# A change to a kernel

A Trainium2 kernel in Tile. Each change is traced through the code before it is run; then its result is given, and at the end why.

## The inputs

From the reference program:

~~~python
D_MODEL = 1024
BATCH = 1
SEQ = 256
DEPTH = 4
N_MIXERS = 3
HEAD_DIM = 64
N_HEADS = 12
MIX_WIDTH = N_HEADS * HEAD_DIM
N_MEM = 256
N_MEM_HEADS = 4
MEM_WIDTH = N_MEM_HEADS * HEAD_DIM
ROPE_DIM = HEAD_DIM // 4
ROPE_THETA = 500000.0
POS_OFFSET_RANGE = 8192
IDX_HEADS = 8
IDX_DIM = 64
TOPK_MAX = 256
QBLOCK_A = 64
DIL_PAIRS = ((128, 1), (512, 4), (2048, 16))
B_GROUP_HEADS = 4
B_V_DIM = MIX_WIDTH // B_GROUP_HEADS
MOBA_BLOCK = 256
MOBA_TOPK = 3
QBLOCK_C = 16
D_FF = -(-8 * D_MODEL // (3 * 256)) * 256
ALPHA = (2 * DEPTH) ** 0.25
BETA = (8 * DEPTH) ** -0.25
LN_EPS = 1e-5
WIDTH_A = 3 * MIX_WIDTH + IDX_HEADS * IDX_DIM + IDX_HEADS + IDX_DIM + MEM_WIDTH
WIDTH_BC = 3 * MIX_WIDTH + MEM_WIDTH
DEPTH_2 = 2
RW_HEADS = 8
RW_HEAD = 64
RW_DIM = RW_HEADS * RW_HEAD
RW_LORA_W = 64
RW_LORA_A = 64
RW_LORA_G = 128
RW_SPLITS = [RW_DIM, 2 * RW_DIM, 3 * RW_DIM, 3 * RW_DIM + RW_LORA_W,
             3 * RW_DIM + RW_LORA_W + RW_LORA_A]
SG_GROUPS = 4
SG_CHUNK = 128
def setup_inputs(seed=0):
    out = dict(first_inputs(seed))
    for name, value in second_inputs(seed + 1).items():
        if name != "x":
            out[name + "_2"] = value
    return out
def setup_inputs(seed=0):
    import zlib
    import numpy as np
    out = dict(_drawn_inputs(seed))
    spreads = {}
    factors = {'mem_ln_g': 8.0,
     'mem_ln_b': 5.239,
     'idx_kn_g': 6.04,
     'idx_kn_b': 8.0,
     'rw_w2_2': 8.0,
     'rw_a0_2': 2.786,
     'rw_k_k_2': 6.945,
     'rw_k_a_2': 4.851,
     'rw_gn_g_2': 8.0,
     'rw_gn_b_2': 8.0,
     'sg_ln_g_2': 8.0,
     'sg_ln_b_2': 8.0,
     'mla_q_norm_2': 8.0,
     'mla_kv_norm_2': 8.0,
     'moe_b_group_2': 8.0,
     'moe_b_expert_2': 8.0}
    for name, (base, spread) in spreads.items():
        noise = np.random.default_rng([zlib.crc32(name.encode()), seed]).standard_normal(out[name].shape)
        drawn = base * np.exp(spread * noise) if base else spread * noise
        out[name] = jnp.asarray(drawn.astype(out[name].dtype))
    for name, factor in factors.items():
        out[name] = (out[name] * factor).astype(out[name].dtype)
    return out
~~~

## The kernel

This version passes the check below. Parts that the changes do not touch are left out, as marked.

~~~python
import itertools
import math
from contextlib import ExitStack, nullcontext
import numpy as np
import concourse.bass as bass
import concourse.tile as tile
from concourse import mybir
from concourse._compat import with_exitstack
from concourse.masks import make_identity
F32 = mybir.dt.float32
F32R = mybir.dt.float32r
I32 = mybir.dt.int32
U8 = mybir.dt.uint8
AF = mybir.ActivationFunctionType
OP = mybir.AluOpType
AX = mybir.AxisListType
PSUM = bass.MemoryType.PSUM
D = 1024
NT = 2
# ... lines 20 to 29 left out
class K:
    def __init__(self, ctx, tc):
# ... lines 32 to 34 left out
        self.sb = ctx.enter_context(tc.tile_pool(name="sb", bufs=2))
        self.ps = ctx.enter_context(tc.tile_pool(name="ps", bufs=2, space=PSUM))
# ... lines 37 to 40 left out
        return self.ps.tile(list(shape), F32, tag="mm", name="mm", bufs=4)
    def at(self, shape=(128, 512)):
        return self.ps.tile(list(shape), F32, tag="at", name="at", bufs=2)
    def tp(self, shape=(128, 512)):
        return self.ps.tile(list(shape), F32, tag="tp", name="tp", bufs=2)
    def w2(self, shape=(128, 512), dt=F32):
        return self.sb.tile(list(shape), dt, tag="w2", name="w2", bufs=NW2)
    def sm(self, n, dt=F32, tag="sm", bufs=8, pad=16, pool=None):
        return (pool or self.sb).tile([128, n], dt, tag=tag, name=tag, bufs=bufs, padded_shape=[128, pad])
# ... lines 50 to 60 left out
    def bcast_row(self, ap, n, tag, bufs, pool=None):
# ... lines 62 to 71 left out
    def rsqrt(self, out, var, eps, **kw):
        nc = self.nc
        n = out.shape[-1]
        kw = kw or dict(tag="rq", pad=4)
        v = self.sm(n, **kw)
        nc.vector.tensor_scalar(v, var, eps, None, op0=OP.add)
        y = self.sm(n, **kw)
        nc.vector.tensor_scalar(y.bitcast(I32), v.bitcast(I32), -0.5, RSQRT_MAGIC, op0=OP.mult, op1=OP.add)
        nc.vector.tensor_scalar(v, v, -0.5, None, op0=OP.mult)
        for it in range(3):
            a = self.sm(n, **kw)
            if n == 1:
                nc.vector.scalar_tensor_tensor(a, y, v, y, op0=OP.mult, op1=OP.mult)
            else:
                nc.vector.tensor_tensor(a, y, y, op=OP.mult)
                nc.vector.tensor_tensor(a, a, v, op=OP.mult)
            y2 = out if it == 2 else self.sm(n, **kw)
            nc.vector.scalar_tensor_tensor(y2, a, 1.5, y, op0=OP.add, op1=OP.mult)
            y = y2
        return out
    def stats(self, x, n):
        nc = self.nc
        k = max(1, n // 512)
        st = self.sb.tile([128, k, 6], F32, tag="bst", name="bst", bufs=4, padded_shape=[128, 2, 6])
        for i in range(k):
            nc.vector.bn_stats(st[:, i, :], x[:, i * (n // k):(i + 1) * (n // k)])
        mv = self.sm(2, tag="mv", bufs=4, pad=4)
        nc.vector.bn_aggr(mv, st)
        return mv
    def xT(self):
        return (self.sb.tile([128, 8, 256], F32R, tag="xh", name="xh", bufs=2),
                self.sb.tile([128, 8, 256], F32R, tag="xl", name="xl", bufs=2))
    def pair(self, pool, tag):
        return [pool.tile([128, 8, 256], F32R, tag=tag + n, name=tag + n, bufs=1) for n in "hl"]
    def transposed(self, x, t, xT):
        hi, lo = xT
        ts = slice(t * 128, t * 128 + 128)
# ... lines 109 to 114 left out
    def split(self, hi, lo, p):
# ... lines 116 to 119 left out
        self.nc.vector.tensor_tensor(lo, p, hi.bitcast(F32), op=OP.subtract)
    def norm_affine(self, out, y, mv, g, b, eps, n=D):
        nc = self.nc
        rs = self.sm(1, tag="lnrs", bufs=4, pad=4)
        self.rsqrt(rs, mv[:, 1:2], eps)
        for i in range(2):
            s = slice(i * n // 2, (i + 1) * n // 2)
            src = y[i] if isinstance(y, list) else y[:, s]
            nc.vector.scalar_tensor_tensor(out[:, s], src, mv[:, 0:1], g[:, s], op0=OP.subtract, op1=OP.mult)
            last = nc.vector.scalar_tensor_tensor(out[:, s], out[:, s], rs, b[:, s], op0=OP.mult, op1=OP.add)
        return last
    def ln_stats(self):
        return self.sb.tile([128, 2, 6], F32, tag="bst", name="bst", bufs=4, padded_shape=[128, 2, 6])
    def ln_half(self, y, ps, alpha, i, st):
        s = slice(i * 512, i * 512 + 512)
        self.nc.vector.scalar_tensor_tensor(y[:, s], y[:, s], alpha, ps[i], op0=OP.mult, op1=OP.add)
        self.nc.vector.bn_stats(st[:, i, :], y[:, s])
    def ln_end(self, y, st, g, b, eps=1e-5, src=None):
        mv = self.sm(2, tag="mv", bufs=4, pad=4)
        self.nc.vector.bn_aggr(mv, st)
        self.load["dve"] += 5500
        return self.norm_affine(y, src or y, mv, g, b, eps)
    def post(self, xs, ps, alpha, g, b, xT=None):
        last = None
        for t in range(NT):
            with self.tc.issue_after(last.ins) if t else nullcontext():
                st = self.ln_stats()
                for i in range(2):
                    self.ln_half(xs[t], ps[t], alpha, i, st)
                last = self.ln_end(xs[t], st, g, b)
# ... lines 150 to 152 left out
    def row_x(self):
        return self.sb.tile([128, D], F32, tag="x", name="x", bufs=2)
# ... lines 155 to 161 left out
        return [p.tile([128, WCOLS], F32R, tag=tag, name=tag, bufs=self.wcount[p]) for tag in ("wh", "wl")]
    def lag(self, kcs, n):
        return min(kcs, max(1, (len(self.wslots) - SPARE) * WCOLS // n))
    def lagged(self, kcs, n):
        lag = self.lag(kcs, n)
        for k in range(kcs + lag):
            if k < kcs:
                yield 0, k
            if k >= lag:
                yield 1, k - lag
    def raw(self):
        return self.sb.tile([128, 2048], F32, tag="raw", name="raw", bufs=NRAW)
    def unit(self, pieces, kn):
        nc = self.nc
        raw = self.raw()
# ... lines 177 to 186 left out
        for k0 in range(0, kn, step):
            k1 = min(kn, k0 + step)
            for c in range(0, ntot, wide):
# ... lines 190 to 194 left out
                (nc.vector if on_dve else nc.gpsimd).tensor_tensor(lo, src, hi.bitcast(F32), op=OP.subtract)
# ... lines 196 to 201 left out
    def mac(self, p, x, t, kc, w, cols, first, last):
# ... lines 203 to 207 left out
        nc.tensor.matmul(p, xh, hi[:, a:b], start=first, stop=False)
        nc.tensor.matmul(p, xl, hi[:, a:b], start=False, stop=False)
        nc.tensor.matmul(p, xh, lo[:, a:b], start=False, stop=last)
    def proj(self, x, w, cols, sink, kdim=D):
# ... lines 212 to 223 left out
    def projT(self, x, w, cols, sink):
        nc = self.nc
        for c0 in cols:
            p = self.mm((128, 2, 256))
            ws = self.unit([w[:, c0:c0 + 256]], 8)
            for f in range(2):
                for kc in range(8):
                    wh, wl = ws[kc][0]
                    fs = slice(f * 128, f * 128 + 128)
# ... lines 233 to 236 left out
    def proj_full(self, x, w, kdim, first=0):
        ps = {t: [self.mm() for _ in range(2)] for t in range(NT)}
        kcs = kdim // 128
        at = lambda k: (k + first) % kcs
# ... lines 241 to 243 left out
        for t, k in self.lagged(kcs, 1024):
            if k == len(ws):
                n = min(2, kcs - k)
                ws += self.unit([w[at(k) * 128:(at(k) + n) * 128, :]], n)
# ... lines 248 to 250 left out
            for h in range(2):
                self.mac(ps[t][h], x, t, at(k), ws[k], (512 * h, 512 * h + 512), k == 0, k == kcs - 1)
        for h in range(2):
            for k in tail:
                self.mac(ps[1][h], x, 1, at(k), ws[k], (512 * h, 512 * h + 512), k == 0, k == kcs - 1)
# ... lines 256 to 264 left out
class First(K):
# ... lines 266 to 302 left out
    def sin_reduced(self, out, ang, off):
# ... lines 304 to 307 left out
        nc.vector.tensor_scalar(k, k, 12582912.0, 12582912.0, op0=OP.add, op1=OP.subtract)
# ... lines 309 to 319 left out
    def rope(self, v, t):
# ... lines 321 to 323 left out
        bc = lambda j: self.cs[:, t, j, None, None, :].to_broadcast([128, nh, 2, 8])
# ... lines 325 to 328 left out
        nc.vector.tensor_tensor(h[:, :, 0, :], a[:, :, 0, :], b[:, :, 1, :], op=OP.subtract)
# ... lines 330 to 341 left out
    def softmax_T(self, t, heads, mask, W, scale=SCALE):
        nc = self.nc
        n = len(heads)
        p = self.at((128, 512 // W, W))
        s = self.s_tile()[:, :512].rearrange("p (j w) -> p j w", w=W)
        mx = self.sm(n, tag="amx", pad=4)
        for j, (q, k) in enumerate(heads):
# ... lines 349 to 352 left out
        nm = self.sm(n, tag="anm", pad=4)
        nc.vector.tensor_scalar(nm, mx, -scale, None, op0=OP.mult)
        sums = self.sm(n, tag="asums", pad=4)
# ... lines 356 to 358 left out
        rs = self.sm(n, tag="ars", pad=4)
        nc.vector.reciprocal(rs, sums)
        for j in range(n):
            nc.vector.tensor_scalar(s[:, j, :], s[:, j, :], rs[:, j:j + 1], None, op0=OP.mult)
# ... lines 363 to 366 left out
        tp = self.tp((128, 4, 128))
# ... lines 368 to 379 left out
    def attn_plain(self, t, qkT, vt, mask, mixT):
# ... lines 381 to 385 left out
        for b0 in range(0, 12, 8):
            oT = self.mm((128, 4, 128))
            hmax = min(12, b0 + 8)
            for h0 in range(b0, hmax, 2 * per):
                for par in range(2):
                    hs = list(range(h0 + par, min(hmax, h0 + 2 * per), 2))
                    r = slice(64 * par, 64 * par + 64)
                    PT = self.softmax_T(t, [(qkT[r, h // 2, t * 128:(t + 1) * 128], qkT[r, 6 + h // 2, 0:W]) for h in hs],
                                        mask, W)
                    for j, h in enumerate(hs):
# ... lines 396 to 399 left out
            ts = slice(t * 128, t * 128 + 128)
            self.split(mixT[0][:, c0:c0 + n, ts], mixT[1][:, c0:c0 + n, ts], oT[:, :n, :])
    def attn_dilated(self, t, qkT, vt, mixT):
# ... lines 403 to 405 left out
        for h in range(4):
            heads = []
            for g in range(3):
                hh = 4 * g + h
                r = slice(64 * (hh % 2), 64 * (hh % 2) + 64)
                heads.append((qkT[r, hh // 2, t * 128:(t + 1) * 128], qkT[r, 6 + hh // 2, 0:W]))
            s = self.s_tile()[:, :3 * W].rearrange("p (g w) -> p g w", g=3)
            mx = self.sm(3, tag="amx", pad=4)
            per = 512 // W
            p = None
            for g, (q, k) in enumerate(heads):
                if g % per == 0:
                    p = self.at((128, per, W))
# ... lines 419 to 421 left out
            nm = self.sm(1, tag="anm", pad=4)
            nc.vector.tensor_reduce(nm, mx, axis=AX.X, op=OP.max, negate=True)
            nc.vector.tensor_scalar(nm, nm, SCALE, None, op0=OP.mult)
            sm = self.sm(1, tag="asums", pad=4)
            nc.scalar.activation(out=s, in_=s, func=AF.Exp, bias=nm, scale=SCALE, accum_out=sm)
            rs = self.sm(1, tag="ars", pad=4)
            nc.vector.reciprocal(rs, sm)
# ... lines 429 to 431 left out
            nc.vector.tensor_scalar(P, P, rs, None, op0=OP.mult)
# ... lines 433 to 440 left out
            for a in range(0, 192, 64):
                ch, ro = divmod(r0 + a, 128)
# ... lines 443 to 445 left out
            if h % 2 == 1:
                c0 = 3 * (h // 2)
                ts = slice(t * 128, t * 128 + 128)
                self.split(mixT[0][:, c0:c0 + 3, ts], mixT[1][:, c0:c0 + 3, ts], oT[:, 0:3, :])
    def attn_mem(self, t, qmT, mkT, mv, mixT):
        nc = self.nc
        oT = self.mm((128, 4, 128))
        for par in range(2):
            r = slice(64 * par, 64 * par + 64)
            p = self.at((128, 2, 256))
# ... lines 456 to 460 left out
            for j in range(2):
                h = 2 * j + par
                for kt in range(2):
                    nc.tensor.matmul(oT[r, j, :], mv[:, kt, h * 64:h * 64 + 64], PT[:, 2 * j + kt, :],
                                     start=(kt == 0), stop=(kt == 1))
        ts = slice(t * 128, t * 128 + 128)
        self.split(mixT[0][:, 6:8, ts], mixT[1][:, 6:8, ts], oT[:, 0:2, :])
    def softmax_full(self, P, p, scale):
        nc = self.nc
        nm = self.sm(2, tag="anm", pad=4)
        nc.vector.tensor_reduce(nm, p, axis=AX.X, op=OP.max, negate=True)
        nc.vector.tensor_scalar(nm, nm, scale, None, op0=OP.mult)
        sums = self.sm(2, tag="asums", pad=4)
# ... lines 474 to 476 left out
        rs = self.sm(2, tag="ars", pad=4)
        nc.vector.reciprocal(rs, sums)
        for j in range(2):
            nc.vector.tensor_scalar(P[:, j, :], P[:, j, :], rs[:, j:j + 1], None, op0=OP.mult)
    def mem_setup(self, ms):
        A = self.A
        g = self.bcast_row(A["mem_ln_g"], D, "gb", 2)
        b = self.bcast_row(A["mem_ln_b"], D, "gb", 2)
        self.memT = self.pair(self.s1, "mem")
        for t, m in enumerate(ms):
            mv = self.stats(m, D)
            self.norm_affine(m, m, mv, g, b, 1e-5)
            self.transposed(m, t, self.memT)
    def mem_kv(self, i):
        mkT = self.s1.tile([128, 2, 256], F32, tag="mkT", name="mkT", bufs=1)
        mv = self.s1.tile([128, 2, 256], F32, tag="mv", name="mv", bufs=1)
        def sink(chunk, ps):
            for t in range(2):
                k = self.w2((128, 256))
                self.evac(k, ps[t][:, 0:256], 256)
                self.evac(mv[:, t, :], ps[t][:, 256:512], 256)
                self.qk_transposed(mkT, k, t, [0, 128])
        self.proj(self.memT, self.A["w_mem_kv"][i], [[(0, 512)]], sink)
        return mkT, mv
# ... lines 501 to 503 left out
    def layer_body(self, i, xs, xT):
# ... lines 505 to 508 left out
        A = self.A
        kind, j = i % 3, i // 3
        if i:
            mkT, mv = self.mem_kv(i)
# ... lines 513 to 522 left out
        def heads(dst, ps, t, o0):
            c = self.w2()
            self.evac(c, ps[t])
            self.rope(c.rearrange("p (h d) -> p h d", d=64), t)
            self.qk_transposed(dst, c, t, [0, 128, 256, 384], o0)
        def sink_qkv(chunk, ps):
            c0 = chunk[0][0]
            for t in range(NT):
                if c0 < 1536:
                    heads(qkT, ps, t, c0 // 128)
# ... lines 533 to 540 left out
        if kind == 0:
            kng = self.bcast_row(A["idx_kn_g"][j], 64, "kn", 2)
            knb = self.bcast_row(A["idx_kn_b"][j], 64, "kn", 2)
            def sink_idx(chunk, ps):
                for t in range(NT):
                    if chunk[0][0] == 2304:
                        heads(smT, ps, t, 0)
# ... lines 548 to 553 left out
                    rs = self.sm(1, tag="lnrs", bufs=4, pad=4)
                    self.rsqrt(rs, mvv[:, 1:2], 1e-5)
                    kn = c[:, 0:64]
                    nc.vector.tensor_scalar(kn, kv, mvv[:, 0:1], rs, op0=OP.subtract, op1=OP.mult)
# ... lines 558 to 566 left out
            if i == 0:
                ms = [arena[:, 1536 + t * D:1536 + (t + 1) * D] for t in range(2)]
# ... lines 569 to 578 left out
        for n, chunk in enumerate(chunks):
            if n in MEM_T[kind]:
                self.attn_mem(MEM_T[kind].index(n), smT[:, 5:7, :], mkT, mv, mixT)
            self.proj(xT, w, [chunk], sink_qkv)
            if i == 0 and chunk[0][0] == 512:
                mkT, mv = self.mem_kv(0)
# ... lines 585 to 588 left out
        g1 = self.bcast_row(A["ln1_g"][i], D, "gb", 2)
        b1 = self.bcast_row(A["ln1_b"][i], D, "gb", 2)
# ... lines 591 to 599 left out
        ps = self.proj_full(mixT, A["w_out"][i], D)
# ... lines 601 to 604 left out
        for c in range(6):
# ... lines 606 to 616 left out
            for t in range(NT):
# ... lines 618 to 625 left out
                hs, ts = slice(4 * c, 4 * c + n // 128), slice(t * 128, t * 128 + 128)
                self.split(hT[0][:, hs, ts], hT[1][:, hs, ts], tp[:, :n // 128, :])
        g2 = self.bcast_row(A["ln2_g"][i], D, "gb", 2)
        b2 = self.bcast_row(A["ln2_b"][i], D, "gb", 2)
        ps = self.proj_full(hT, A["w_down"][i], D_FF)
        self.lo_dve = False
        return self.post(xs, ps, ALPHA, g2, b2, self.xT())
    def topk(self, t, smT, wi, amask):
# ... lines 634 to 637 left out
        for hs in [range(a + par, a + 2 * per, 2) for a in range(0, 8, 2 * per) for par in range(2)]:
            p = self.at((128, per, W))
            for j, h in enumerate(hs):
                r = slice(64 * (h % 2), 64 * (h % 2) + 64)
# ... lines 642 to 644 left out
            for j, h in enumerate(hs):
# ... lines 646 to 649 left out
            yield
# ... lines 651 to 653 left out
        for r in range(8):
# ... lines 655 to 658 left out
            yield
# ... lines 660 to 663 left out
        yield
    def run(self, depth=4):
        nc = self.nc
        A = self.A
# ... lines 668 to 678 left out
FIRST = ["x", "mem", "positions", "mem_ln_g", "mem_ln_b", "w_in_a", "idx_kn_g", "idx_kn_b", "w_in_b", "w_in_c",
# ... lines 680 to 696 left out
class Second(First):
# ... lines 698 to 703 left out
        self.slot = c.tile([128, SLOTS], F32, name="slot")
        nc.gpsimd.iota(self.slot, pattern=[[1, SLOTS]], base=0, channel_multiplier=0, allow_small_or_imprecise_dtypes=True)
# ... lines 706 to 722 left out
    def mixer_masks(self, c):
# ... lines 724 to 747 left out
        self.bd = c.tile([128, 128], F32, name="bd")
        nc.vector.memset(self.bd, 0.0)
        nc.vector.memset(self.bd[0:64, 0:64], 1.0)
        nc.vector.memset(self.bd[64:128, 64:128], 1.0)
# ... lines 752 to 754 left out
    def mem2_setup(self):
        nc = self.nc
        self.mem2T = self.pair(self.xa, "mem")
        for t in range(2):
            m = self.raw()[:, 0:D]
            nc.sync.dma_start(out=m, in_=self.A2["mem"][0, t * 128:(t + 1) * 128, :])
            self.transposed(m, t, self.mem2T)
    def params_T(self):
        nc = self.nc
        A = self.A2
# ... lines 765 to 768 left out
        for n, k in spec:
# ... lines 770 to 775 left out
            self.pc[n] = slice(o, o + k)
            o += k
        tp = self.tp((128, 512))
# ... lines 779 to 784 left out
    def mixer_ab(self, xT, side):
        nc = self.nc
        A = self.A2
# ... lines 788 to 793 left out
        g2 = self.s2.tile([128, 512], F32, name="g2")
        nc.gpsimd.dma_start(out=g2, in_=A["rw_g2"][0])
        w = A["ab_w_in"][0]
        lor = self.s2.tile([128, 2, 256], F32, name="lor")
        def mix_sink(dst):
            def f(c0, p):
# ... lines 800 to 802 left out
                nc.vector.tensor_tensor(d[:, :, 1:256], c[:, :, 0:255], p[:, :, 1:256], op=OP.subtract)
# ... lines 804 to 815 left out
        sg = lor[:, 1, :]
        nc.scalar.activation(out=sg, in_=sg, func=AF.Tanh, scale=0.5)
        nc.vector.tensor_scalar(sg, sg, 1.0, 0.5, op0=OP.add, op1=OP.mult)
        gng = self.bcast_row(A["rw_gn_g"][0], 512, "gb", 2)
        gnb = self.bcast_row(A["rw_gn_b"][0], 512, "gb", 2)
        def project(hf):
            f0 = 256 * hf
            op = {n: self.s3.tile([128, 2, 256], F32, tag="op" + n, name="op" + n, bufs=2 if n == "r" else 1)
# ... lines 824 to 828 left out
        def prepare(hf, op):
            Kq, R, V = op["k"], op["r"], op["v"]
            f0 = 256 * hf
            zp = self.at((128, 2, 256))
            ap = self.at((128, 2, 256))
            for i in range(2):
                fs = slice(f0 + 128 * i, f0 + 128 * i + 128)
                nc.tensor.matmul(zp[:, i, :], wa[0:64, fs], lw[0:64, :], start=True, stop=True)
                nc.tensor.matmul(ap[:, i, :], wa[64:128, fs], lor[64:128, 0, :], start=True, stop=True)
            KK = self.s3.tile([128, 512], F32, tag="opb", name="opb", bufs=1).rearrange("p (i t) -> p i t", i=2)
            EP = self.s3.tile([128, 512], F32, tag="opa", name="opa", bufs=1).rearrange("p (i t) -> p i t", i=2)
            AA = self.w2((128, 2, 256))
            lg = EP
            for i in range(2):
                j = 2 * hf + i
                nc.scalar.activation(out=lg[:, i, :], in_=zp[:, i, :], func=AF.Tanh, scale=0.5, bias=half[:, j:j + 1])
# ... lines 845 to 850 left out
            yield
# ... lines 852 to 858 left out
            nc.vector.tensor_tensor(lg, CC, lg, op=OP.subtract)
# ... lines 860 to 862 left out
            ecc = self.s2.tile([128, 2, 4], F32, tag="ecc", name="ecc", bufs=2)
            nc.vector.tensor_copy(out=ecc, in_=ec.rearrange("p i (c s) -> p i c s", s=64)[:, :, :, 63])
            yield
            n2 = self.tp((128, 2, 2, 2))
            for i in range(2):
                for t in range(NT):
                    nc.tensor.matmul(n2[:, i, t, :], sq[:, i, t * 128:(t + 1) * 128], self.bd[:, 0:128:64], start=True, stop=True)
            n2s = self.sm(8, tag="n2", pool=self.s2)
            nc.vector.tensor_copy(out=n2s, in_=n2.rearrange("p a b c -> p (a b c)"))
            rn = self.sm(8, tag="n2", pool=self.s2)
            self.rsqrt(rn, n2s, 0.0, tag="n2q", pool=self.s2)
            nc.vector.tensor_scalar(rn, rn, 1.0e12, None, op0=OP.min)
            rnb = self.w2((128, 8, 64))
            nc.vector.tensor_copy(out=rnb, in_=rn[:, :, None].to_broadcast([128, 8, 64]))
            rnT = self.tp((128, 2, 256))
            for i in range(2):
                for t in range(NT):
                    q = 4 * i + 2 * t
                    nc.tensor.transpose(rnT[:, i, t * 128:(t + 1) * 128],
                                        rnb[:, q:q + 2, :].rearrange("p h d -> p (h d)"), self.ident)
            nc.vector.tensor_tensor(KK, KK, rnT, op=OP.mult)
            yield
            nc.vector.scalar_tensor_tensor(EP, KK, -1.0, EP, op0=OP.mult, op1=OP.mult)
            nc.vector.tensor_tensor(KK, KK, AA, op=OP.mult)
            nc.vector.tensor_tensor(KK, KK, enc, op=OP.mult)
            for i in range(2):
                j = 2 * hf + i
                nc.vector.tensor_scalar(AA[:, i, :], AA[:, i, :], 1.0, col("rw_k_a", j), op0=OP.subtract, op1=OP.mult)
            nc.vector.scalar_tensor_tensor(Kq, AA, 1.0, Kq, op0=OP.add, op1=OP.mult)
            RK = AA
            for i in range(2):
                j = 2 * hf + i
                nc.vector.scalar_tensor_tensor(RK[:, i, :], R[:, i, :], col("rw_r_k", j), Kq[:, i, :], op0=OP.mult, op1=OP.mult)
            nc.vector.tensor_tensor(Kq, Kq, enc, op=OP.mult)
            nc.vector.tensor_tensor(R, R, ec, op=OP.mult)
            yield
            bp = self.at((128, 2, 2, 2))
            for i in range(2):
                for t in range(NT):
                    nc.tensor.matmul(bp[:, i, t, :], RK[:, i, t * 128:(t + 1) * 128], self.bd[:, 0:128:64], start=True, stop=True)
            bon = self.s2.tile([128, 8], F32, tag="bon", name="bon", bufs=2)
            nc.vector.tensor_copy(out=bon, in_=bp.rearrange("p a b c -> p (a b c)"))
            op.update(a=EP, b=KK, ecc=ecc, bon=bon)
        def chains(hf, op):
            return [self.rwkv_pair(2 * hf + i, *[op[n][:, i, :] for n in "abkrv"], op["ecc"][:, i, :],
                                   op["bon"][:, 4 * i:4 * i + 4], gng, gnb, sg, g2, mixT) for i in range(2)]
        def aside(n):
            for _ in itertools.islice(side, n):
                pass
        op0 = project(0)
        self.lo_dve = False
        aside(SIDE[0])
        interleave(prepare(0, op0))
        aside(SIDE[1])
        first = chains(0, op0)
        for i in range(6):
            for g in first:
                next(g)
        aside(SIDE[2])
        op1 = project(1)
        interleave(*first, prepare(1, op1))
        aside(SIDE[3])
        interleave(*chains(1, op1))
        return mixT
    def rwkv_pair(self, j, AT, BT, KT, RT, V, ecc, bon, gng, gnb, sg, g2, mixT):
        nc = self.nc
        mats = self.s2.tile([128, 4, 4, 128], F32, tag="mats", name="mats", bufs=2)
        for t in range(NT):
            ts = slice(t * 128, t * 128 + 128)
            for h in range(2):
                r = slice(64 * h, 64 * h + 64)
                p = self.at((128, 4, 128))
                for o, L in ((0, BT), (2, KT)):
                    nc.tensor.matmul(p[:, o, :], L[r, ts], AT[r, ts], start=True, stop=True)
                    nc.tensor.matmul(p[:, o + 1, :], L[r, ts], RT[r, ts], start=True, stop=True)
                nc.vector.tensor_tensor(mats[:, 2 * t + h, :, :].rearrange("p (a b) t -> p a b t", b=2),
                                        p.rearrange("p (a b) t -> p a b t", b=2),
                                        self.rwmask[:, None, :, :].to_broadcast([128, 2, 2, 128]), op=OP.mult)
                yield
        tk = self.s2.tile([128, NT, 3, 128], F32, tag="tk", name="tk", bufs=2)
        rh = self.s2.tile([128, NT, 2, 128], F32, tag="rh", name="rh", bufs=2)
        for t in range(NT):
            ts = slice(t * 128, t * 128 + 128)
            tp = self.tp((128, 4, 128))
            for i, src in enumerate((BT, KT, V, AT)):
                nc.tensor.transpose(tp[:, i, :], src[:, ts], self.ident)
# ... lines 949 to 954 stand in the diff
        nc.vector.tensor_tensor(E, E, self.ident[:, None, :].to_broadcast([128, 4, 128]), op=OP.add)
        Dm = self.s2.tile([128, 4, 128], F32, tag="D", name="D", bufs=2)
        def flip(dst, src):
            tp = self.tp((128, 4, 128))
            for q in range(4):
                nc.tensor.transpose(tp[:, q, :], src[:, q, :], self.ident)
            self.evac(dst, tp)
        flip(Dm, E)
        yield
        av = self.at((128, NT, 2, 128))
        for q in range(4):
            t, h = divmod(q, 2)
            nc.tensor.matmul(av[:, t, h, :], mats[:, q, 2, :], tk[:, t, 2, :], start=True, stop=True)
        for h in range(2):
            self.evac(rh[:, :, h, 64:128], av[:, :, h, 64 * h:64 * h + 64], 128)
        yield
        for m in (2, 4, 8, 16, 32):
            fp = self.at((128, 4, 128))
            for q in range(4):
                nc.tensor.matmul(fp[:, q, :], LT[:, q, :], Dm[:, q, :], start=True, stop=True)
            F = self.s2.tile([128, 512], F32, tag="F", name="F", bufs=2).rearrange("p (q c) -> p q c", q=4)
            nc.vector.tensor_tensor(F, fp, self.lvm[m][:, None, :].to_broadcast([128, 4, 128]), op=OP.mult)
            yield
            gp = self.at((128, 4, 128))
            for q in range(4):
                nc.tensor.matmul(gp[:, q, :], E[:, q, :], F[:, q, :], start=True, stop=True)
            nc.vector.tensor_tensor(Dm, Dm, gp, op=OP.add)
            yield
            flip(E, Dm)
            yield
        hgp = self.at((128, NT, 2, 2, 64))
        for q in range(4):
            nc.tensor.matmul(hgp[:, q // 2, :, q % 2, :], E[:, q, :], rh[:, q // 2, q % 2, :], start=True, stop=True)
# ... lines 988 to 1006 stand in the diff
            t, ch = divmod(c, 2)
            r = slice(64 * ch, 64 * ch + 64)
            pp = self.tp((128, 128))
            nc.tensor.matmul(pp, heads(t, 0, r), tk[r, t, 0, :], start=True, stop=True)
            nc.vector.tensor_tensor(Pm[:, c - 1, :], pp, self.bd, op=OP.mult)
            nc.vector.tensor_tensor(Pm[:, c - 1, :], Pm[:, c - 1, :], self.ident, op=OP.add)
            yield
        qp = self.at((128, 256))
        for q in range(4):
            t, h = divmod(q, 2)
            nc.tensor.matmul(qp[64 * h:64 * h + 64, t * 128:(t + 1) * 128], HG[:, t, 0, h, :], mats[:, q, 1, :], start=True, stop=True)
        QT = self.s2.tile([128, 256], F32, tag="QT", name="QT", bufs=2)
# ... lines 1019 to 1064 stand in the diff
        tpf = tp.rearrange("p t d -> p (t d)")
        self.split(mixT[0][:, j, :], mixT[1][:, j, :], tpf)
    def gelu(self, out, p):
        self.nc.scalar.activation(out=out, in_=p, func=AF.Gelu_apprx_tanh)
    def spatial(self, xT, w, cols, mixT):
        nc = self.nc
        A = self.A2
        lg = self.bcast_row(A["sg_ln_g"][0].rearrange("g d -> (g d)"), 512, "gb", 2)
        lb = self.bcast_row(A["sg_ln_b"][0].rearrange("g d -> (g d)"), 512, "gb", 2)
        ws = self.w2((128, 4, 128))
        nc.gpsimd.dma_start(out=ws, in_=A["sg_ws"][0].rearrange("g t s -> t g s"))
        wp = self.tp((128, 4, 128))
        for g in range(4):
            nc.tensor.transpose(wp[:, g, :], ws[:, g, :], self.ident)
        wT = self.s2.tile([128, 512], F32, tag="HG", name="wT", bufs=2).rearrange("p (g t) -> p g t", g=4)
        causal = self.w2((128, 128))
        nc.vector.tensor_tensor(causal, self.upper, self.ident, op=OP.add)
        nc.vector.tensor_tensor(wT, wp, causal[:, None, :].to_broadcast([128, 4, 128]), op=OP.mult)
        u = [None] * NT
        s0 = self.pc["sg_b"].start
        yt = [None] * NT
        def sink(chunk, ps):
            for t in range(NT):
                if chunk[0][0] == 1792:
                    u[t] = self.s3.tile([128, 512], F32, tag="op" + "ab"[t], name="u", bufs=1)
                    self.gelu(u[t], ps[t])
                    continue
                z = self.w2((128, 512))
                self.gelu(z, ps[t])
                mv = self.sm(8).rearrange("p (q s) -> p q s", s=2)
                for g in range(4):
                    st = self.sb.tile([128, 6], F32, tag="bst", name="bst", bufs=4, padded_shape=[128, 12])
                    nc.vector.bn_stats(st, z[:, g * 128:(g + 1) * 128])
                    nc.vector.bn_aggr(mv[:, g, :], st)
                rs = self.sm(4)
                self.rsqrt(rs, mv[:, :, 1], 1e-5)
                for g in range(4):
                    gs = slice(g * 128, g * 128 + 128)
                    nc.vector.tensor_scalar(z[:, gs], z[:, gs], mv[:, g, 0:1], rs[:, g:g + 1], op0=OP.subtract, op1=OP.mult)
                nc.vector.tensor_tensor(z, z, lg, op=OP.mult)
                nc.vector.tensor_tensor(z, z, lb, op=OP.add)
                p = self.at((128, 4, 128))
                for g in range(4):
                    nc.tensor.matmul(p[:, g, :], wT[:, g, :], z[:, g * 128:(g + 1) * 128], start=True, stop=True)
                yb = self.w2((128, 512))
                for g in range(4):
                    gs = slice(g * 128, g * 128 + 128)
                    nc.vector.scalar_tensor_tensor(yb[:, gs], p[:, g, :], cols[:, s0 + g:s0 + g + 1], u[t][:, gs],
                                                   op0=OP.add, op1=OP.mult)
                tp = self.tp((128, 4, 128))
                for g in range(4):
                    nc.tensor.transpose(tp[:, g, :], yb[:, g * 128:(g + 1) * 128], self.ident)
                ts = slice(t * 128, t * 128 + 128)
                self.split(mixT[0][:, 4:8, ts], mixT[1][:, 4:8, ts], tp)
        self.proj(xT, w, [[(1792, 2304)], [(2304, 2816)]], sink)
    def mla(self, x, xT):
        nc = self.nc
        A = self.A2
        kpe = [None] * NT
        qT = self.s2.tile([128, 16, 256], F32, name="qT")
        kT = self.s2.tile([128, 16, 256], F32, name="kT")
        vv = self.s2.tile([128, NT, 1024], F32, name="vv")
        ring = self.s2.tile([128, 6, 512], F32, name="ring")
        self.attn_ring(3, [ring[:, i, :] for i in range(6)])
        cT = self.xT()
        gq = self.bcast_row(A["mla_q_norm"][0], 256, "gb", 2)
        gk = self.bcast_row(A["mla_kv_norm"][0], 256, "gb", 2)
        def sink(chunk, ps):
            i = chunk[0][0] // 256
            for t in range(NT):
                p = ps[t][:, 0:256]
                if i == 0:
                    k = self.s2.tile([128, 32], F32, tag="kpe", name="kpe", bufs=2)
                    nc.vector.tensor_copy(out=k, in_=ps[t][:, 256:288])
                    kpe[t] = k
                c = self.w2((128, 256))
                ss = self.sm(1, tag=f"ss{t}", bufs=4, pad=4, pool=self.s2)
                nc.scalar.activation(out=c, in_=p, func=AF.Square, accum_out=ss)
                nc.vector.tensor_scalar(ss, ss, 1.0 / 256, None, op0=OP.mult)
                rs = self.sm(1, tag=f"ss{t}", bufs=4, pad=4, pool=self.s2)
                self.rsqrt(rs, ss, 1e-6)
                nc.vector.scalar_tensor_tensor(c, p, rs, (gq, gk)[i], op0=OP.mult, op1=OP.mult)
# ... lines 1147 to 1149 left out
                ts = slice(t * 128, t * 128 + 128)
# ... lines 1151 to 1167 left out
        def sink_k(chunk, ps):
            c = chunk[0][0] // 512
            for t in range(NT):
# ... lines 1171 to 1173 left out
                nc.gpsimd.tensor_copy(out=k[:, :, 64:96], in_=kpe[t][:, None, :].to_broadcast([128, 4, 32]))
# ... lines 1175 to 1183 left out
        for t in range(NT):
# ... lines 1185 to 1187 left out
            for b0 in range(0, 16, 8):
                oT = self.mm((128, 4, 128))
                for h0 in range(b0, b0 + 8, per):
                    hs = list(range(h0, h0 + per))
                    PT = self.softmax_T(t, [(qT[0:96, h, t * 128:(t + 1) * 128], kT[0:96, h, 0:W]) for h in hs],
                                        self.cmask[:, 256 - W:256], W, sc)
                    for j, h in enumerate(hs):
                        r = slice(64 * (h % 2), 64 * (h % 2) + 64)
# ... lines 1196 to 1199 left out
                ts = slice(t * 128, t * 128 + 128)
# ... lines 1201 to 1203 left out
    def rope2(self, v, t, nh):
        nc = self.nc
        h = v.rearrange("p h (a d) -> p h a d", a=2)
        bc = lambda j: self.cs2[:, t, j, None, None, :].to_broadcast([128, nh, 2, 16])
# ... lines 1208 to 1211 left out
        nc.vector.tensor_tensor(h[:, :, 0, :], a[:, :, 0, :], b[:, :, 1, :], op=OP.subtract)
# ... lines 1213 to 1216 left out
    def xa_kv(self, l, tiles):
        kT, v = self.kv_views(tiles)
        w = self.A2["xa_wkv"][l]
        for c in range(0, 1024, 256):
            self.projT(self.mem2T, w, [c], lambda c0, p: self.evac(kT[:, c0 // 128:c0 // 128 + 2, :], p))
            yield
# ... lines 1223 to 1226 left out
        for c in (1024, 1536):
            self.proj(self.mem2T, w, [[(c, c + 512)]], sink)
            yield
    def xattn(self, l, xT, kv):
        nc = self.nc
        A = self.A2
# ... lines 1233 to 1245 left out
        for t in range(NT):
            ts = slice(t * 128, t * 128 + 128)
            for h0 in range(0, 4, 2):
                p = self.at((128, 2, 256))
# ... lines 1250 to 1265 left out
    def moe_route(self, l, xs):
        nc = self.nc
        A = self.A2
# ... lines 1269 to 1277 left out
        rp = self.at((128, NT, 64))
        for t in range(NT):
# ... lines 1280 to 1286 left out
            lp = self.at((128, 512))[:, :36]
# ... lines 1288 to 1292 left out
        cp = self.at((128, 512))[:, :32]
# ... lines 1294 to 1298 left out
        nc.vector.tensor_scalar(rounds[:, 0:8], rounds[:, 0:8], 12582912.0, 12582912.0, op0=OP.add, op1=OP.subtract)
# ... lines 1300 to 1303 left out
        for t in range(NT):
            p = self.at((128, 512))[:, :32]
# ... lines 1306 to 1313 left out
    def moe(self, l, xs, routes, ln):
# ... lines 1315 to 1325 left out
        for gi in range(NG):
            es = slice(gi * EG, gi * EG + EG)
# ... lines 1328 to 1334 left out
        st = [self.ln_stats() for _ in range(NT)]
        for n in range(2):
            for t in range(NT):
                nc.vector.bn_stats(st[t][:, n, :], y[t][n])
        for t in range(NT):
            self.ln_end(xs[t], st[t], *ln, src=y[t])
# ... lines 1341 to 1343 left out
    def overflow(self, l, xs, rk, gm, ri, combine):
        nc, tc = self.nc, self.tc
        any_r = nc.values_load(ri[0:1, 8:9], min_val=0, max_val=8)
        with tc.If(any_r > 0):
            for gi in range(NG):
                n = nc.values_load(ri[0:1, gi:gi + 1], min_val=0, max_val=8)
                es = slice(gi * EG, gi * EG + EG)
# ... lines 1351 to 1363 left out
    def sm2(self, n, tag):
        return self.s2.tile([128, n], F32, tag=tag, name=tag, bufs=8, padded_shape=[128, 40])
    def onehots(self, O, Og, rk, gm, n):
# ... lines 1367 to 1370 left out
        nc.vector.tensor_tensor(o, self.slot[:, None, :].to_broadcast(sh), rk[:, :, None].to_broadcast(sh), op=OP.is_equal)
        nc.vector.tensor_tensor(og, o, gm[:, :, None].to_broadcast(sh), op=OP.mult)
    def route(self, lp, br, t):
        nc = self.nc
        PAD = -2.0e30
        sm = lambda n: self.sm(n, tag=f"rt{t}", bufs=18, pool=self.s2)
# ... lines 1377 to 1388 left out
        sg = sm(1)
        nc.scalar.activation(out=eg, in_=lg[:, 0:4], func=AF.Exp, bias=nm, accum_out=sg)
        pg = sm(1)
        nc.vector.reciprocal(pg, sg)
# ... lines 1393 to 1398 left out
        nc.vector.tensor_tensor(el[:, 0:32].rearrange("p (g e) -> p g e", g=4), lg[:, 4:36].rearrange("p (g e) -> p g e", g=4),
                                gadd[:, :, None].to_broadcast([128, 4, 8]), op=OP.add)
# ... lines 1401 to 1414 left out
        nc.vector.tensor_tensor(d, top[:, 1:2], top[:, 0:1], op=OP.subtract)
# ... lines 1416 to 1424 left out
        s2 = sm2(32)
        nc.vector.tensor_tensor(s2, both, best, op=OP.subtract)
        g = sm2(32)
        nc.vector.tensor_scalar(g, s2, w2, None, op0=OP.mult)
# ... lines 1429 to 1431 left out
        return self.s2.tile([128, 2048], F32, tag="spill", name="spill", bufs=1)
    def group_tile(self):
        return self.s2.tile([128, 8, 128], F32, tag="xg", name="xg", bufs=1)
    def moe_sources(self, l, gi):
        A = self.A2
        es = slice(gi * EG, gi * EG + EG)
        for n in ("moe_w_gate", "moe_w_up"):
            for kc in range(8):
                yield A[n][l][es, kc * 128:(kc + 1) * 128, :].rearrange("e p n -> p e n")
        for n in range(2):
            for kc in range(4):
                yield A["moe_w_down"][l][es, kc * 128:(kc + 1) * 128, 512 * n:512 * n + 512].rearrange("e p n -> p e n")
# ... lines 1444 to 1478 left out
    def moe_group(self, l, gi, xs, O, Og, combine, own=False):
# ... lines 1480 to 1490 left out
        tp = self.tp((128, 2, 128))
# ... lines 1492 to 1496 left out
        for _ in range(2):
            p = self.at()
            for kc in range(8):
                r = load()
                for e in range(EG):
                    ss = slice(e * SLOTS, (e + 1) * SLOTS)
# ... lines 1503 to 1509 left out
        tp = self.tp((128, 4, 128))
# ... lines 1511 to 1514 left out
        for n in range(2):
            p = self.at()
            for kc in range(4):
                r = load()
                for e in range(EG):
                    ss = slice(e * SLOTS, (e + 1) * SLOTS)
# ... lines 1521 to 1525 left out
    def run2(self, xs, xT, upto=99):
        A = self.A2
        tc = self.tc
        rows = lambda n, l: self.bcast_row(A[n][l], D, "gb", 2)
        pool = lambda n: tc.tile_pool(name=n, bufs=1)
        pre = lambda *spots: self.moe_prefetch(*spots)
        with ExitStack() as ctx:
# ... lines 1533 to 1537 left out
            for l in range(2):
                self.moe_start(l)
                if l == 0:
                    self.kv = ctx.enter_context(pool("kv"))
                    with pool("ops") as self.s3, pool("mix0") as self.s2:
# ... lines 1543 to 1551 left out
                ps = self.proj_full(mixT, A["ab_w_out" if l == 0 else "mla_w_out"][0], D, 4 - 4 * l)
# ... lines 1553 to 1556 left out
                with pool(f"mr{l}") as self.mr:
# ... lines 1558 to 1563 left out
                    ps = self.proj_full(oT, A["xa_wo"][l], D)
# ... lines 1565 to 1577 left out
    def moe_spots(self, lasting, shared, leave):
        while True:
            yield from lasting
            if not leave or len(self.moe_todo) > KEEP:
                yield from shared
            yield from ["raw"] * NRAW
@with_exitstack
def whole_kernel(ctx, tc, first, second, out):
    nc = tc.nc
    k = Second(ctx, tc)
    with tc.tile_pool(name="s1", bufs=1) as k.s1:
        k.setup(first)
# ... lines 1590 to 1599 left out
def kernel(**inputs):
# ... lines 1601 to 1611 left out
    first = {n: arg(n) for n in FIRST}
    second = {n: arg(n + "_2") for n in _SECOND}
    out = nc.dram_tensor("out_0_dram", (1, 256, D), F32, kind="ExternalOutput").ap()
    with _tile.TileContext(nc, schedule_with_timeline_sim=True) as tc:
        whole_kernel(tc, first, second, out)
    r = _run(nc, [arrays], core_ids=[0])
    return r.results[0]["out_0_dram"]
~~~

## The check

Each version is built for the chip and then run in the instruction-level simulator with its race detector on. The run must end, and the outputs must be finite and agree with the reference within bounds. A version can fail by a data race, a semaphore race, a deadlock, NaN or inf, wrong values, a read of memory that it has not written, or a refusal by the build. The simulator fills memory that was never written with NaN and refuses most reads of bytes that still belong to an earlier tile. Tile gives a tile its slot at its first write; tiles of one tag take their slots in the order in which the code first writes them, while other ready work may be reordered; a deadlock over slots is found when the kernel is built.

## Change 1, to the kernel above

~~~diff
--- before.py
+++ after.py
@@ -949,6 +949,23 @@
             self.evac(tk[:, t, :, :], tp[:, 0:3, :], 384)
             self.evac(rh[:, t, :, 0:64], tp[:, 3, :].rearrange("p (h d) -> p h d", h=2), 128)
             yield
+        js = slice(128 * j, 128 * j + 128)
+        def make_gates(pool, tag, bufs):
+            gp = self.at((128, 2, 128))
+            for t in range(NT):
+                nc.tensor.matmul(gp[:, t, :], sg[:, t * 128:(t + 1) * 128], g2[:, js], start=True, stop=True)
+            g = pool.tile([128, 512], F32, tag=tag, name="gates", bufs=bufs).rearrange("p (a d) -> p a d", a=4)
+            nc.vector.tensor_tensor(g[:, 0:2, :], gp, gng[:, None, js].to_broadcast([128, 2, 128]), op=OP.mult)
+            for q in range(4):
+                t, h = divmod(q, 2)
+                hs = slice(64 * h, 64 * h + 64)
+                nc.vector.scalar_tensor_tensor(g[:, 2 + t, hs], tk[:, t, 2, hs], bon[:, q:q + 1],
+                                               gnb[:, 128 * j + 64 * h:128 * j + 64 * h + 64], op0=OP.mult, op1=OP.add)
+            nc.vector.tensor_tensor(g[:, 2:4, :], g[:, 2:4, :], gp, op=OP.mult)
+            return g
+        if j >= 2:
+            gates = make_gates(self.s3, "op" + "ab"[j % 2], 1)
+            yield
         LT = mats[:, :, 0, :]
         E = self.s2.tile([128, 4, 128], F32, tag="E", name="E", bufs=2)
         nc.vector.tensor_tensor(E, LT, self.lv0[:, None, :].to_broadcast([128, 4, 128]), op=OP.mult)
@@ -988,19 +1005,9 @@
         HG = self.s2.tile([128, 512], F32, tag="HG", name="HG", bufs=2).rearrange("p (t x h d) -> p t x h d", t=NT, x=2, h=2)
         self.evac(HG, hgp)
         yield
-        js = slice(128 * j, 128 * j + 128)
-        gp = self.at((128, 2, 128))
-        for t in range(NT):
-            nc.tensor.matmul(gp[:, t, :], sg[:, t * 128:(t + 1) * 128], g2[:, js], start=True, stop=True)
-        gb = self.s2.tile([128, 4, 128], F32, tag="D", name="gates", bufs=2)
-        nc.vector.tensor_tensor(gb[:, 0:2, :], gp, gng[:, None, js].to_broadcast([128, 2, 128]), op=OP.mult)
-        for q in range(4):
-            t, h = divmod(q, 2)
-            hs = slice(64 * h, 64 * h + 64)
-            nc.vector.scalar_tensor_tensor(gb[:, 2 + t, hs], tk[:, t, 2, hs], bon[:, q:q + 1], gnb[:, 128 * j + 64 * h:128 * j + 64 * h + 64],
-                                           op0=OP.mult, op1=OP.add)
-        nc.vector.tensor_tensor(gb[:, 2:4, :], gb[:, 2:4, :], gp, op=OP.mult)
-        yield
+        if j < 2:
+            gates = make_gates(self.s2, "D", 2)
+            yield
         heads = lambda t, x, r: HG[r, t, x].rearrange("p h d -> p (h d)")
         Pm = self.s2.tile([128, 512], F32, tag="F", name="Pm", bufs=2)[:, 0:256].rearrange("p (c d) -> p c d", c=2)
         for c in (1, 2):
@@ -1019,46 +1026,44 @@
         nc.vector.tensor_tensor(QT, qp, RT, op=OP.add)
         yield
         yp = self.at((128, NT, 128))
-        first = True
-        for q in range(4):
-            t, h = divmod(q, 2)
-            hs = slice(64 * h, 64 * h + 64)
-            nc.tensor.matmul(yp[:, t, hs], mats[:, q, 1, :], HG[:, t, 1, h, :], start=first, stop=False, skip_group_check=True)
-            first = False
-            nc.tensor.matmul(yp[:, t, hs], mats[:, q, 3, :], tk[:, t, 2, hs], start=False, stop=False, skip_group_check=True)
-        yield
+        y = self.s2.tile([128, 256], F32, tag="QT", name="y", bufs=2).rearrange("p (t d) -> p t d", t=NT)
+        def local(t):
+            for h in range(2):
+                q, hs = 2 * t + h, slice(64 * h, 64 * h + 64)
+                nc.tensor.matmul(yp[:, t, hs], mats[:, q, 1, :], HG[:, t, 1, h, :], start=(q == 0), stop=False, skip_group_check=True)
+                nc.tensor.matmul(yp[:, t, hs], mats[:, q, 3, :], tk[:, t, 2, hs], start=False, stop=False, skip_group_check=True)
+        def norm(t):
+            tag = f"pr{j % 2}{t}"
+            mv = self.sm(4, tag=tag, bufs=2, pad=4, pool=self.s2).rearrange("p (q s) -> p q s", s=2)
+            for h in range(2):
+                st = self.s2.tile([128, 6], F32, tag=tag + "s", name="bst", bufs=2)
+                nc.vector.bn_stats(st, yp[:, t, 64 * h:64 * h + 64])
+                nc.vector.bn_aggr(mv[:, h, :], st)
+            rs = self.sm(2, tag=tag, bufs=2, pad=4, pool=self.s2)
+            self.rsqrt(rs, mv[:, :, 1], 64e-5, tag=f"prq{j % 2}{t}", pad=2, pool=self.s2)
+            for h in range(2):
+                hs = slice(64 * h, 64 * h + 64)
+                nc.vector.scalar_tensor_tensor(y[:, t, hs], yp[:, t, hs], mv[:, h, 0:1], gates[:, t, hs], op0=OP.subtract, op1=OP.mult)
+                nc.vector.scalar_tensor_tensor(y[:, t, hs], y[:, t, hs], rs[:, h:h + 1], gates[:, 2 + t, hs], op0=OP.mult, op1=OP.add)
         S = None
         for c in range(4):
             t, ch = divmod(c, 2)
             r = slice(64 * ch, 64 * ch + 64)
             if c > 0:
                 nc.tensor.matmul(yp[r, t, :], QT[:, c * 64:(c + 1) * 64], S, start=False, stop=True, skip_group_check=True)
-            if c == 3:
-                break
-            zp = self.tp((128, 128))
-            nc.tensor.matmul(zp, tk[r, t, 0, :], heads(t, 1, r), start=True, stop=False)
-            nc.tensor.matmul(zp, tk[r, t, 1, :], tk[r, t, 2, :], start=False, stop=(c == 0))
-            if c > 0:
-                nc.tensor.matmul(zp, Pm[:, c - 1, :], S, start=False, stop=True)
-            S = self.s2.tile([128, 128], F32, tag="S", name="S", bufs=4)
-            nc.vector.scalar_tensor_tensor(S, zp, ecc[:, c:c + 1], self.bd, op0=OP.mult, op1=OP.mult)
+            if c < 3:
+                zp = self.tp((128, 128))
+                nc.tensor.matmul(zp, tk[r, t, 0, :], heads(t, 1, r), start=True, stop=False)
+                nc.tensor.matmul(zp, tk[r, t, 1, :], tk[r, t, 2, :], start=False, stop=(c == 0))
+                if c > 0:
+                    nc.tensor.matmul(zp, Pm[:, c - 1, :], S, start=False, stop=True)
+                S = self.s2.tile([128, 128], F32, tag="S", name="S", bufs=4)
+                nc.vector.scalar_tensor_tensor(S, zp, ecc[:, c:c + 1], self.bd, op0=OP.mult, op1=OP.mult)
+            if c < 2:
+                local(c)
+            else:
+                norm(c - 2)
             yield
-        tag = f"pr{j % 2}"
-        mv = self.sm(8, tag=tag, bufs=4, pad=8, pool=self.s2).rearrange("p (q s) -> p q s", s=2)
-        for q in range(4):
-            t, h = divmod(q, 2)
-            st = self.s2.tile([128, 6], F32, tag=tag + "s", name="bst", bufs=4, padded_shape=[128, 12])
-            nc.vector.bn_stats(st, yp[:, t, 64 * h:64 * h + 64])
-            nc.vector.bn_aggr(mv[:, q, :], st)
-        rs = self.sm(4, tag=tag, bufs=4, pad=8, pool=self.s2)
-        self.rsqrt(rs, mv[:, :, 1], 64e-5, tag=f"prq{j % 2}", pad=4, pool=self.s2)
-        y = self.s2.tile([128, 512], F32, tag="F", name="y", bufs=2)[:, 0:256].rearrange("p (t d) -> p t d", t=NT)
-        for q in range(4):
-            t, h = divmod(q, 2)
-            hs = slice(64 * h, 64 * h + 64)
-            nc.vector.scalar_tensor_tensor(y[:, t, hs], yp[:, t, hs], mv[:, q, 0:1], gb[:, t, hs], op0=OP.subtract, op1=OP.mult)
-            nc.vector.scalar_tensor_tensor(y[:, t, hs], y[:, t, hs], rs[:, q:q + 1], gb[:, 2 + t, hs], op0=OP.mult, op1=OP.add)
-        yield
         tp = self.tp((128, 2, 128))
         for t in range(NT):
             nc.tensor.transpose(tp[:, t, :], y[:, t, :], self.ident)
~~~

### Trace

1. Hunks in order.
- Hunk 1: adds `js` and `make_gates` (PSUM tag "at", shape (128,2,128); SBUF tile [128,512]). For j >= 2 it is called early into `self.s3`, tags "opa"/"opb", bufs 1, with one extra yield.
- Hunk 2: removes the inline gates block. For j < 2 it calls `make_gates(self.s2, "D", 2)` at the old place.
- Hunk 3: `y` moves from tag "F" to tag "QT" (bufs 2). The `yp` matmuls become `local(t)`, issued at c=0,1 inside the loop. The norm becomes `norm(t)` at c=2,3, with new small tags `pr{j%2}{t}`, `…s` and `prq…`. The `break` at c==3 and the yield after the `yp` block go.

2. Early gates into "opa"/"opb". Does the slot free in time?
- In `chains(1, op1)`, `EP` (tag "opa") and `KK` (tag "opb") each hold both i halves. They are passed as AT and BT to j=2 and j=3.
- Their readers are the `mats` matmuls and `nc.tensor.transpose(tp[:, i, :], src[:, ts], self.ident)`. These occupy 4+2 = 6 yields per generator.
- The body of `interleave` is left out. With round-robin stepping, step 6 of j=3 is traced before step 7 of j=2.
- j=2 gates then take "opa" after the last read of `EP`, and j=3 gates take "opb" after the last read of `KK`.
- Those earlier reads need only "at"/"tp" slots traced before `gp`, so no cycle forms.
- `spatial` also writes `u[t]` under "opa"/"opb". Where it is called is left out. A later `u` waits for the gates' last read in `norm`; an earlier one has its reads traced earlier.
- Inputs: `tk[:, t, 2, hs]` is written by the evac just above for t=0,1. `bon`, `sg`, `g2`, `gng` and `gnb` exist before the chains start.
- The shape [128,512] matches the tag size. Each DVE op has at most one PSUM tensor input, `gp`.

3. Gates for j < 2 under "D". The old tile was [128,4,128] and the new one is [128,512], both 2048 bytes per partition. It is written after the last `flip(E, Dm)`, so each chain's `Dm` slot has been read out. The gates of j=0,1 are now released at `norm(1)`, which is before `Dm` of j=2,3 is written. This place is closed.

4. `yp` accumulation flags. `yp` is 2×128 fp32 = 1 KiB, inside one bank. The Trainium skill, page "PSUM — Partial Sum Buffer", states three things. A first matmul clears the written-bits of the whole bank on the quadrants it writes. A later matmul adds where the bit is set and overwrites where it is clear. Vector reads and writes leave the bits alone.
- c=0: no S matmul. `local(0)`: q=0 has `start=True` over 128 partitions, which clears the bank bits and writes columns 0:64. The second matmul adds. q=1 overwrites columns 64:128, then adds.
- c=1 (t=0, r=64:128): `yp[r, 0, :]` adds onto set bits. `local(1)`: q=2,3 use `start=False` on clear bits at columns 128:256, so each overwrites and then adds.
- c=2 (t=1, r=0:64): adds onto bits set by `local(1)`. `norm(0)` then reads t=0, which has been complete since c=1.
- c=3 (t=1, r=64:128): adds. `norm(1)` reads t=1, which is now complete.
- The old behaviour is kept: `local(t)` precedes every S matmul into that t. The `zp` matmuls with `start=True` go to a "tp" tile in another bank.

5. Bank conflict. `norm(0)` reads `yp` on VectorE between the c=2 and c=3 matmuls into the same bank. Both accesses fall within one tile, and Tile serializes same-bank pairs of two engines within a tensor. The same skill page allows a synchronised read in the middle of an accumulation. `stop=True` followed by more adds was already present at c=1,2,3.

6. Small tags.
- `pr{j%2}{t}` with bufs 2 holds `mv` (4 columns, pad 4) and `rs` (2 columns): two tiles in two slots.
- `st` has two tiles in two slots.
- `rsqrt` with n=2 and pad 2 uses the default bufs 8. It allocates v, y, then a and y2 for it=0, a and y2 for it=1, and a for it=2, which is 7 tiles.
- The reuse by j+2 follows the release by j.
- `mv[:, :, 1]` is [128,2], matching `rs`. The indices `gates[:, t]` and `gates[:, 2 + t]` match the old `gb`.
- The space change is a few small tiles.

7. `y` under "QT", bufs 2. Who holds the two slots when `y` is first written?
- `QT` is written by `nc.vector.tensor_tensor(QT, qp, RT, op=OP.add)`.
- Its readers are `nc.tensor.matmul(yp[r, t, :], QT[:, c * 64:(c + 1) * 64], S, ...)` at c=1,2,3.
- Two chains run together: `interleave(*first, prepare(1, op1))` runs j=0,1 and `interleave(*chains(1, op1))` runs j=2,3.
- Both take the same branch, so their yield counts are equal. j=0,1 were also stepped in lockstep by `for g in first: next(g)`.
- Trace order on the tag: QT(j0), QT(j1), y(j0) at its c=2, y(j1) at its c=2.
- When y(j0) is first written in `norm(0)`, both slots are held by QT tiles whose last read is at c=3.

8. Can a QT tile be released through reordering?
- QT(j0)'s last read is the c=3 matmul into `yp[64:128, 1, :]`.
- That matmul is traced after `norm(0)`'s `scalar_tensor_tensor(y[:, t, hs], yp[:, t, hs], ...)`, which reads `yp[:, 0, hs]` on all 128 partitions.
- The columns are disjoint, but the bank and quadrants 2 and 3 are shared. The bank-level serialization of step 5 makes the matmul wait for that vector instruction.
- That vector instruction is y(j0)'s first write, and it waits for a "QT" slot. So QT(j0) cannot be released before y(j0) has a slot.
- The other slot: QT(j1) is released by j1's c=3 matmul, which by the same edge waits for y(j1)'s first write.
- y(j1) needs a slot too, and it comes after y(j0) in the tag's write order.
- The cycle is: y(j0) write → free "QT" slot → c=3 matmul of j0 or j1 → y write of that chain.
- A single chain alone would have used the second slot; two concurrent chains leave none. Before the change, `y` sat under "F" after the whole loop, where `Pm` had been last read at c=2.

9. Remaining places. Removing the `break` adds one yield per chain, with no effect on data. The "at" tag (bufs 2) holds both `yp` tiles across the loop while `prepare` asks for `bp`. That wait ends when a `yp` is released and existed before. The final `tp` transposes read `y[:, t, :]`, which is fully written by `norm(0)` and `norm(1)`.

10. Weighing. Gates, flags, shapes and small tags close. The "QT" sharing leaves `y` needing a third slot while both `QT` tiles wait, through same-bank ordering on `yp`, for the very instruction that writes `y`. The finding rests on the two chains being stepped together and on the bank edge following trace order; the body of `interleave` is not printed. A slot deadlock is found at build, before any value is computed. The forecast is a deadlock reported when the kernel is built.

Verdict before the run: it deadlocks (chance of passing: 17 in 100).

### Result

The version deadlocked.

~~~text
DeadlockException: Deadlock detected!
Tile gb_15994 (needed by I-15995, InstDMACopy from kernel.py::63) is waiting for a slot of tag 'gb' (without tag= or offset=, a tile's tag is its name) of pool 'sb' (bufs=2); all of that tag's slots are held by gb_13161, gb_13163.
Tile xkh_22297 (needed by I-22299, InstDMACopy from kernel.py::1454) is waiting for a slot of tag 'xkh' (without tag= or offset=, a tile's tag is its name) of pool 'kv' (bufs=1); all of that tag's slots are held by xkh_12702.
Tile y_14288 (needed by I-14365, InstTensorScalarPtr from kernel.py::1046) is waiting for a slot of tag 'QT' of pool 'mix0' (bufs=2); all of that tag's slots are held by QT_14278, QT_14285.
Tile at_14482 (needed by I-14483, InstMatmult from kernel.py::936) is waiting for a slot of tag 'at' (without tag= or offset=, a tile's tag is its name) of pool 'ps' (bufs=2); all of that tag's slots are held by at_14287, at_14298.
Tile xkl_22298 (needed by I-22300, InstDMACopy from kernel.py::1454) is waiting for a slot of tag 'xkl' (without tag= or offset=, a tile's tag is its name) of pool 'kv' (bufs=1); all of that tag's slots are held by xkl_12703.
Tile memh_18897 (needed by I-18899, InstDMACopy from kernel.py::1454) is waiting for a slot of tag 'memh' (without tag= or offset=, a tile's tag is its name) of pool 'xa' (bufs=1); all of that tag's slots are held by memh_16287.
Tile meml_18898 (needed by I-18900, InstDMACopy from kernel.py::1454) is waiting for a slot of tag 'meml' (without tag= or offset=, a tile's tag is its name) of pool 'xa' (bufs=1); all of that tag's slots are held by meml_16288.
Tile wh_15937 (needed by I-15939, InstActivation from kernel.py::193) is waiting for a slot of tag 'wh' (without tag= or offset=, a tile's tag is its name) of pool 'wp' (bufs=4); all of that tag's slots are held by wh_15895, wh_15899, wh_15903, wh_15907.
[cut]
~~~

## Trying a fix

Steps 7 and 8 already found this. `y_14288` is y of j=0, `QT_14278` and `QT_14285` are both chains' QT, and `at_14287`, `at_14298` are likely their `yp`. A repair can give `y` a slot that needs no c=3 matmul; tag "F" qualifies, since `Pm` is last read by `zp` at c=2.

~~~diff
--- before.py
+++ after.py
@@ -1027,5 +1027,5 @@
         yield
         yp = self.at((128, NT, 128))
-        y = self.s2.tile([128, 256], F32, tag="QT", name="y", bufs=2).rearrange("p (t d) -> p t d", t=NT)
+        y = self.s2.tile([128, 512], F32, tag="F", name="y", bufs=2)[:, 0:256].rearrange("p (t d) -> p t d", t=NT)
         def local(t):
             for h in range(2):
~~~

`y` now waits only for `Pm`, whose last read stands before `norm(0)` in the same iteration and needs nothing from `y`. The c=3 matmuls can then run and release both QT tiles. Tag "F" keeps its size and its two slots, so the patch adds no space. What remains is a hidden second fault: the early gates under "opa" and "opb", whose other users are partly left out, or the rounding-up of the many small norm tiles. Chance of passing: 85 in 100.

The patched version passed the check.

The run confirms that "F" frees a slot for `y` in time; it does not test the bank edge or the early gates alone, and the patched version was not run on a chip. The patch cures the fault for the check. It gives up only the move of `y` to "QT", so later `F` tiles again wait for `y`. The forecast's risk about "opa" and "opb" rested partly on left-out lines.

## Why change 1 failed

The deciding rule is Tile's: a slot frees only after its tile's last use, here a read, and tiles of one tag take slots in the order of their first writes in the code. What protected these lines before the change was that `y` sat under "F" and was written after the loop, so both the reads of `Pm` and the c=3 read of `QT` came first. The same-bank edge on `yp` is likely, since no message names it. The build yields nothing to run.

On a chip. The build stops while the instructions are being ordered, so no program exists and nothing reaches a chip.

The trace in hindsight. Steps 7 and 8 decided it, and the message confirms that two `QT` tiles hold both slots against `y`. That supports the interleaving of the two chains, which the left-out body of `interleave` had kept open.

Step 5 is false in "followed by more adds was already present at c=1,2,3": nothing follows c=3, so it holds for c=1,2. Step 1 misses that the yield after the norm goes. Step 9's "adds one yield per chain" is true of the `break` alone; over the whole change one yield is added in the loop and two go, so each chain has one fewer.

Step 2's round-robin order rested on the left-out `interleave`. Step 9's `bp` wait is not borne out: the tile that the message shows waiting for "at" belongs to the first matmul into `p` for `mats` (line 936), not to `bp`. The patched version keeps the early gates, the `yp` flags and the small tags, which the trace had closed, and passes with them.

To carry over. When a tile is moved to another tag or its first write is moved earlier, count the tiles of that tag that are live at that write across all interleaved chains. Then check whether the holders' last readers are ordered behind that same write.
